# A change to a kernel

A Trainium2 kernel in Tile for eight cores. Each change is traced through the code before it is run; then its result is given, and at the end why.

## The inputs

From the reference program:

~~~python
D_MODEL = 2048
BATCH = 1
SEQ = 256
DEPTH = 1
CHUNK = 64
H_A = 8
DK_A = 128
DV_A = 128
D_A = H_A * DK_A
H_B = 8
DH_B = 128
D_B = H_B * DH_B
N_PAST_CHUNKS = 8
BAND = N_PAST_CHUNKS + 1
REL_FUTURE = CHUNK - 1
REL_PAST = 2 * CHUNK - 1
N_REL = REL_FUTURE + REL_PAST + 1
D_FF = -(-8 * D_MODEL // (3 * 256)) * 256
N_IN = 4 * D_A + 3 * D_B + 2 * D_MODEL
EPS = 1e-6
kernel_name = "hybrid_hgrn2_chunkattn_gated_block"
_drawn_inputs = setup_float32
def setup_float32(seed: int = 0) -> dict:
    key = jax.random.key(0)
    ks = jax.random.split(key, 16)
    f32 = jnp.float32
    def nrm(k, shape, scale):
        return jax.random.normal(k, shape, f32) * scale
    return {
        "x": nrm(ks[0], (BATCH, SEQ, D_MODEL), 1.0),
        "w_in": nrm(ks[1], (DEPTH, D_MODEL, N_IN), D_MODEL ** -0.5),
        "b_gate": nrm(ks[2], (DEPTH, 2 * D_MODEL), 0.02),
        "norm_mix": 1.0 + nrm(ks[3], (DEPTH, D_MODEL), 0.02),
        "norm_ffn": 1.0 + nrm(ks[4], (DEPTH, D_MODEL), 0.02),
        "hgrn_lb_logits": nrm(ks[5], (DEPTH + 1, D_A), 0.5),
        "hgrn_out_gain": 1.0 + nrm(ks[6], (DEPTH, D_A), 0.02),
        "q_gain": 1.0 + nrm(ks[7], (DEPTH, DH_B), 0.02),
        "k_gain": 1.0 + nrm(ks[8], (DEPTH, DH_B), 0.02),
        "rel_bias": nrm(ks[9], (DEPTH, H_B, N_REL), 0.1),
        "w_proj_a": nrm(ks[10], (DEPTH, D_A, D_MODEL), D_A ** -0.5),
        "w_proj_b": nrm(ks[11], (DEPTH, D_B, D_MODEL), D_B ** -0.5),
        "w_out": nrm(ks[12], (DEPTH, D_MODEL, D_MODEL), D_MODEL ** -0.5),
        "w_ffn_in": nrm(ks[13], (DEPTH, D_MODEL, 2 * D_FF), D_MODEL ** -0.5),
        "w_ffn_out": nrm(ks[14], (DEPTH, D_FF, D_MODEL), D_FF ** -0.5),
    }
def setup_float32(seed=0):
    import zlib
    import numpy as np
    out = dict(_drawn_inputs(seed))
    spreads = {}
    factors = {'b_gate': 8.0,
     'norm_mix': 5.508,
     'norm_ffn': 16.623,
     'hgrn_lb_logits': 2.881,
     'hgrn_out_gain': 7.943,
     'q_gain': 8.0,
     'k_gain': 8.0,
     'rel_bias': 24.472}
    for name, (base, spread) in spreads.items():
        noise = np.random.default_rng([zlib.crc32(name.encode()), seed]).standard_normal(out[name].shape)
        drawn = base * np.exp(spread * noise) if base else spread * noise
        out[name] = __import__('jax').numpy.asarray(drawn.astype(out[name].dtype))
    for name, factor in factors.items():
        out[name] = (out[name] * factor).astype(out[name].dtype)
    return out
def setup_inputs():
    return {k: jnp.asarray(v).astype(jnp.bfloat16) for k, v in setup_float32(0).items()}
~~~

## The kernel

This version passes the check below. Parts that the changes do not touch are left out, as marked.

~~~python
import numpy as np
import ml_dtypes
from concourse import bass, mybir
ACT = mybir.ActivationFunctionType
OP = mybir.AluOpType
BF = mybir.dt.bfloat16
F32 = mybir.dt.float32
I32 = mybir.dt.int32
AX = mybir.AxisListType
GROUPS = [list(range(8))]
EIGHT = ("core_a", "core_b", "hbm")
EPS = 1e-6
D = 2048
KT = 16
FH = 704
SYNC = mybir.DependencyInfo(mybir.DependencyClass.Sync, mybir.DependencyReason.DATA)
LEVELS = (128, 64, 32, 16, 8, 4, 2, 1)
C_ID, C_J, C_MASK, C_BLK = 0, 128, 256, 448
def input_shard_spec():
    return {
        "norm_ffn": (None, EIGHT),
        "hgrn_lb_logits": (None, EIGHT),
        "hgrn_out_gain": (None, EIGHT),
        "rel_bias": (None, EIGHT, None),
        "w_proj_a": (None, None, EIGHT),
        "w_proj_b": (None, None, EIGHT),
        "w_out": (None, None, EIGHT),
        "w_ffn_out": (None, None, EIGHT),
    }
def _constants():
    c = np.zeros((128, 576), np.float32)
    c[:, C_ID : C_ID + 128] = np.eye(128)
    c[:, C_J : C_J + 128] = np.eye(128)[::-1]
    s = (np.arange(128) % 32)[:, None]
    t = np.arange(32)[None, :]
    for j, b in enumerate((16, 8, 4, 2, 1)):
        ok = (s // (2 * b) == t // (2 * b)) & (s % (2 * b) < b) & (t % (2 * b) >= b)
        c[:, C_MASK + 32 * j : C_MASK + 32 * j + 32] = ok
    c[:, C_MASK + 160 : C_MASK + 192] = s == t
    c[:, C_BLK : C_BLK + 128] = (np.arange(128)[:, None] // 32) == (np.arange(128)[None, :] // 32)
    return c.astype(ml_dtypes.bfloat16)
def kernel(tc, ins, outs):
    nc = tc.nc
    V, S, P, T, Q = nc.vector, nc.scalar, nc.gpsimd, nc.tensor, nc.sync
    out = outs[0]
    consts = nc.inline_tensor(_constants(), name="consts_tab")
    relx = nc.dram_tensor("relx", [384], BF)
# ... lines 48 to 52 left out
    ):
        def bank(pool=psA):
            return pool.tile([128, 512], F32, name="bank", tag="bank")
        def bankb():
            return bank(psB)
        def tl(shape, dt, name, tag=None):
            return sb.tile(shape, dt, name=name, tag=tag or name)
        cst = tl([128, 576], BF, "cst")
        zid = tl([128, 384], BF, "zid")
        ones = tl([128, 1], BF, "ones")
        ident = cst[:, C_ID : C_ID + 128]
        anti = cst[:, C_J : C_J + 128]
        mask = cst[:, C_MASK : C_MASK + 192]
        blk = cst[:, C_BLK : C_BLK + 128]
        w_fq = tl([128, 2, KT, 128], BF, "w_fq", "s_fq")
        w_qk = tl([128, KT, 256], BF, "w_qk", "s_b")
        w_ig = tl([128, KT, 256], BF, "w_ig", "s_ig")
        w_v = tl([128, 1, KT, 128], BF, "w_v")
        w_g = tl([128, KT, 512], BF, "w_g", "s_g")
        w_pa = tl([128, 8, 256], BF, "w_pa")
        w_pb = tl([128, 8, 256], BF, "w_pb")
        w_o = tl([128, KT, 256], BF, "w_o")
        w_fhi = tl([128, KT, 2, 320], BF, "w_fhi")
        w_half = tl([128, KT, 2, 64], BF, "w_half", "s_half")
        w_flo = tl([128, KT, 2, 384], BF, "w_flo")
        x_own = tl([128, 2, 256], BF, "x_own")
        x_sb = tl([128, 2, D], BF, "x_sb", "s_x")
        hT = tl([128, KT, 256], BF, "hT", "s_h")
        rmix = tl([16, 128], BF, "rmix")
        rows = tl([16, 128], BF, "rows")
        gmix = tl([128, 16], F32, "gmix")
        cols = tl([128, 16], F32, "cols")
        onesf = tl([128, 256], F32, "onesf")
# ... lines 86 to 89 left out
        V.memset(ones[:], 1.0)
        V.memset(zid[:], 0.0)
        def rpow(dst, src):
            P.tensor_scalar(dst, src, EPS, None, OP.add)
            P.tensor_tensor(dst, dst, mhalf[:, 0 : src.shape[-1]], OP.pow)
        snd = [tl([128, 8, 2, 128], BF, "snd_qk", "s_y"), tl([128, 8, 2, 128], BF, "snd_ig", "s_yB")]
        for t in snd:
            V.memset(t[:], 0.0)
        order = []
        depth = [4]
        def load(dst, src, after=None):
            n = depth[0]
            i = Q.dma_start(out=dst, in_=src).ins
            for dep in ([order[-n].name] if len(order) >= n else []) + ([after.name] if after else []):
                tc.add_manual_dep(i, dep, SYNC, reason="load order")
            order.append(i)
            return i
        Q.dma_start(out=rmix[:], in_=ins["norm_mix"][0, :].rearrange("(k p) -> k p", p=128))
        Q.dma_start(out=cst[:, 0:128], in_=consts[:, 0:128])
        for h in range(2):
            for c in range(2):
                Q.dma_start(out=x_sb[:, h, 1024 * c : 1024 * c + 1024], in_=ins["x"][0, 128 * h : 128 * h + 128, 1024 * c : 1024 * c + 1024])
        tc.keep_in_program_order(S.preload_act_table_set("exp_and_others"))
        P.dma_start(out=rows[6:8], in_=ins["hgrn_lb_logits"][:, :])
        P.dma_start(out=rows[8:9], in_=ins["q_gain"][:, :])
        P.dma_start(out=rows[9:10], in_=ins["k_gain"][:, :])
        P.dma_start(out=rows[0:2], in_=ins["norm_ffn"][0, :].rearrange("(k p) -> k p", p=128))
        pid_q = nc.sync.partition_id()
        pid_p = nc.gpsimd.partition_id()
        slot_s = (nc.scalar.partition_id() % 4) * 2
        slot_v = (nc.vector.partition_id() % 4) * 2
        from_v = nc.vector.partition_id() // 2
        rel_row = tl([1, 384], BF, "rel_row")
        gain_bc = tl([128, 128], BF, "gain_bc")
        for j in range(2):
            P.dma_start(
                out=rows[2 + 2 * j : 4 + 2 * j],
                in_=ins["b_gate"][0, bass.ds(pid_p * 256 + D * j, 256)].rearrange("(k p) -> k p", p=128),
            )
        P.dma_start(out=rel_row[:, 64:255], in_=ins["rel_bias"][0, :, :])
        P.dma_start(out=cst[:, 128:576], in_=consts[:, 128:576])
        P.dma_start(out=gain_bc[:], in_=ins["hgrn_out_gain"][0, :].partition_broadcast(128))
        wi = ins["w_in"][0].rearrange("(k p) n -> p k n", p=128)
        def load_heads(dst, ty, ks, after=None):
            for k in ks:
                load(dst[:, k : k + 4], wi[:, k : k + 4, bass.ds(pid_q * 128 + 1024 * ty, 128)], after)
                after = None
        def load_pair(dst, c0):
            for k in range(0, KT, 4):
                load(dst[:, k : k + 4], wi[:, k : k + 4, bass.ds(pid_q * 256 + c0, 256)])
        def load_gates(j, ks, after=None):
            for k in ks:
                load(
                    w_g[:, k : k + 4, 256 * j : 256 * j + 256],
                    wi[:, k : k + 4, bass.ds(pid_q * 256 + 7168 + D * j, 256)],
                    after,
                )
                after = None
        K4 = range(0, KT, 4)
        load_pair(w_qk, 4096)
        load_heads(w_fq[:, 0], 1, K4)
        load_heads(w_fq[:, 1], 0, K4[:2])
        def load_proj():
            for w, nm in ((w_pb, "w_proj_b"), (w_pa, "w_proj_a")):
                for k in range(0, 8, 4):
                    load(w[:, k : k + 4], ins[nm][0].rearrange("(k p) n -> p k n", p=128)[:, k : k + 4])
        def load_out(after):
            for k in range(0, KT, 4):
                load(w_o[:, k : k + 4], ins["w_out"][0].rearrange("(k p) n -> p k n", p=128)[:, k : k + 4], after if k == 0 else None)
        wf = ins["w_ffn_in"][0].rearrange("(r e p) n -> p e r n", e=2, p=128)
        def load_ffn(hi, ks, after):
            t, c0, w = (w_fhi, 384, 320) if hi else (w_flo, 0, 384)
            n = ks.step
            for k in ks:
                for u in range(2):
                    load(t[:, k : k + n, u], wf[:, k // 8, k % 8 : k % 8 + n, bass.ds(pid_q * FH + 5632 * u + c0, w)], after)
                    after = None
        pc = bankb()
        T.matmul(pc[:, 0:16], rmix[:], ident[0:16, 0:16], start=True, stop=True)
        V.tensor_copy(gmix[:], pc[:, 0:16])
        ss = tl([128, 2], F32, "ss")
        rstd = tl([128, 2], F32, "rstd")
        junk = tl([128, D], BF, "junk", "s_E")
        diag = tl([128, 256], F32, "diag")
        R = tl([128, 256], F32, "R")
        hbg = tl([128, 4], F32, "hbg")
        lb = tl([128, 8], F32, "lb")
        qk = tl([128, 1], F32, "qk")
        G = tl([128, 256], BF, "G")
        c1, c2, c4, nc4 = (lb[:, i : i + 1] for i in (2, 3, 4, 5))
        def square(h):
            S.activation(junk[:], x_sb[:, h], ACT.Square, scale=D**-0.5, accum_out=ss[:, h : h + 1])
        for h in range(2):
            if h == 0:
                square(0)
            for g4 in range(4):
                pt = bank()
                for j in range(4):
                    k = 4 * g4 + j
                    T.matmul(pt[:, 128 * j : 128 * j + 128], x_sb[:, h, 128 * k : 128 * k + 128], ident, start=True, stop=True)
                if h == 1 and g4 % 2 == 1:
                    for j in range(4):
                        k = 4 * g4 + j
                        S.activation(hT[:, k, 128 * h : 128 * h + 128], pt[:, 128 * j : 128 * j + 128], ACT.Copy, scale=gmix[:, k : k + 1])
                else:
                    V.tensor_tensor(
                        hT[:, 4 * g4 : 4 * g4 + 4, 128 * h : 128 * h + 128],
                        pt[:].rearrange("p (k t) -> p k t", k=4),
                        gmix[:, 4 * g4 : 4 * g4 + 4].unsqueeze(2).to_broadcast([128, 4, 128]),
                        OP.mult,
                    )
        square(1)
        V.tensor_copy(zid[:, 128:256], ident)
        trow = tl([1, 128], BF, "trow")
        srow = tl([1, 128], BF, "srow")
# ... lines 205 to 207 left out
        V.memset(srow[:, 64:128], -1e30)
        V.tensor_copy(rel_row[:, 0:64], rel_row[:, 64:65].to_broadcast([1, 64]))
        V.tensor_copy(rel_row[:, 255:384], rel_row[:, 254:255].to_broadcast([1, 129]))
        rpow(rstd[:], ss[:])
        for h in range(2):
            V.tensor_scalar(diag[:, 128 * h : 128 * h + 128], ident, rstd[:, h : h + 1], None, OP.mult)
        P.dma_start(out=relx[:].rearrange("(o n) -> o n", o=1), in_=rel_row[:])
        def tables():
            T.matmul(pc[:, 16:32], rows[:], ident[0:16, 0:16], start=True, stop=True)
            V.tensor_copy(cols[:], pc[:, 16:32])
            V.tensor_tensor(lb[:, 0:1], cols[:, 7:8], cols[:, 6:7], OP.subtract)
            S.activation(lb[:, 0:1], lb[:, 0:1], ACT.Exp)
            V.tensor_tensor(qk[:], cols[:, 8:9], cols[:, 9:10], OP.mult)
            V.tensor_scalar(hbg[:], cols[:, 2:6], 0.5, None, OP.mult)
            V.tensor_scalar(lb[:, 0:1], lb[:, 0:1], 1.0, None, OP.add)
            V.tensor_scalar(qk[:], qk[:], 128.0**-0.5, None, OP.mult)
            V.reciprocal(lb[:, 1:2], lb[:, 0:1])
            V.tensor_scalar(lb[:, 2:3], lb[:, 1:2], 0.5, 0.5, OP.mult, OP.add)
            V.tensor_scalar(lb[:, 3:4], lb[:, 1:2], -0.5, 0.5, OP.mult, OP.add)
            V.tensor_scalar(lb[:, 4:5], lb[:, 1:2], -0.25, 0.25, OP.mult, OP.add)
            V.tensor_scalar(lb[:, 5:6], lb[:, 1:2], 0.25, -0.25, OP.mult, OP.add)
        def scale_rows():
            pR = bankb()
            for h in range(2):
                w = slice(128 * h, 128 * h + 128)
                T.matmul(pR[:, w], onesf[:, 0:128], diag[:, w], start=True, stop=True)
            S.copy(R[:], pR[:, 0:256])
        xfq = tl([128, 2, 256], F32, "xfq")
        th = tl([128, 2, 256], F32, "th")
        lf = tl([128, 256], F32, "lf")
        b = tl([128, 256], F32, "b")
        k_ = tl([128, 256], BF, "k_")
        q_ = tl([128, 256], BF, "q_")
        d = tl([128, 8, 256], F32, "d", "s_x")
        E_ = tl([128, 8, 256], BF, "E", "s_E")
        qke = tl([128, 16, 256], BF, "qke", "s_qk")
        qe, ke = qke[:, 0:8], qke[:, 8:16]
        natB = tl([128, 2, 256], BF, "natB")
        natI = tl([128, 2, 256], BF, "natI")
        natV = tl([128, 256], BF, "natV")
        def sides(ap, B):
            v = ap.rearrange("p (n w) -> p n w", w=2 * B)
            return v[:, :, 0:B], v[:, :, B : 2 * B]
        def level_diff(ls, p1, p2):
            for l in ls:
                B = LEVELS[l]
                bl, br = sides(b[:], B)
                dl, dr = sides(d[:, l], B)
                mid = bl[:, :, B - 1 : B].to_broadcast([128, 128 // B, B])
                (P if B in p1 else V).tensor_tensor(dl, mid, bl, OP.subtract)
                (P if B in p2 else V).tensor_tensor(dr, br, mid, OP.subtract)
        def level_mult(l0, l1):
            n = l1 - l0
            V.tensor_tensor(ke[:, l0:l1], E_[:, l0:l1], k_[:].unsqueeze(1).to_broadcast([128, n, 256]), OP.mult)
            V.tensor_tensor(qe[:, l0:l1], E_[:, l0:l1], q_[:].unsqueeze(1).to_broadcast([128, n, 256]), OP.mult)
        def project(w):
            p = [bank() for _ in range(2)]
            n = w.shape[-1]
            for k in range(KT):
                for h in range(2):
                    T.matmul(p[h][:, 0:n], hT[:, k, 128 * h : 128 * h + 128], w[:, k], start=k == 0, stop=k == KT - 1)
                if k % 4 == 3 and k < KT - 1:
                    yield
            result["nat"] = p
        def hgrn_front():
            V.tensor_tensor(xfq[:, 0], pfq[0][:, 0:256], R[:], OP.mult)
            S.activation(th[:, 0], xfq[:, 0], ACT.Tanh, scale=0.5)
            S.preload_act_table_set("natural_log_exp_and_others")
            S.activation(lf[:], th[:, 0], ACT.Ln, bias=c1, scale=c2)
            V.tensor_scalar(k_[:], th[:, 0], nc4, c4, OP.mult, OP.add)
        def hgrn_scan():
            V.tensor_tensor_scan(b[:], onesf[:], lf[:], 0.0, OP.mult, OP.add)
            level_diff(range(0, 3), (32,), (32,))
            S.preload_act_table_set("exp_and_others")
            S.activation(E_[:, 0:3], d[:, 0:3], ACT.Exp)
            V.tensor_tensor(xfq[:, 1], pfq[1][:, 0:256], R[:], OP.mult)
            S.activation(th[:, 1], xfq[:, 1], ACT.Tanh, scale=0.5)
        def hgrn_front2():
            level_diff(range(3, 8), (16, 4), (8, 2))
            V.scalar_tensor_tensor(q_[:], th[:, 1], 1.0, xfq[:, 1], OP.add, OP.mult)
            S.activation(E_[:, 3:6], d[:, 3:6], ACT.Exp)
            S.activation(E_[:, 6:8], d[:, 6:8], ACT.Exp)
        def hgrn_mid():
            for l, B in enumerate(LEVELS[:3]):
                el, er = sides(E_[:, l], B)
                V.tensor_tensor(sides(ke[:, l], B)[0], el, sides(k_[:], B)[0], OP.mult)
                V.tensor_tensor(sides(qe[:, l], B)[1], er, sides(q_[:], B)[1], OP.mult)
            level_mult(3, 6)
        anchors = {}
        result = {}
        def attention():
            s4 = tl([128, 4], F32, "s4")
            r4 = tl([128, 4], F32, "r4")
            jk = tl([128, 128], BF, "jk")
            for c in range(2):
                S.activation(jk[:], natB[:, 0, 128 * c : 128 * c + 128], ACT.Square, scale=128**-0.5, accum_out=s4[:, c : c + 1])
            kk = tl([128, 2, 128], F32, "kk")
            V.scalar_tensor_tensor(kk[:].rearrange("p h c -> p (h c)"), natB[:, 1], 1.0 / 128, natB[:, 1], OP.mult, OP.mult)
            V.reduce_sum(s4[:, 2:4], kk[:], axis=AX.X)
            rpow(r4[:], s4[:])
            yield
            qn = tl([128, 4, 128], BF, "qn")
            pt = bankb()
            for c in (2, 3, 0, 1):
                V.tensor_scalar(qn[:, c], natB[:, c // 2, 128 * (c % 2) : 128 * (c % 2) + 128], r4[:, c : c + 1], None, OP.mult)
                T.matmul(pt[:, 128 * c : 128 * c + 128], qn[:, c], ident, start=True, stop=True)
            yield
            qT = tl([128, 256], BF, "qT")
            kT = tl([128, 256], BF, "kT")
            S.copy(kT[:], pt[:, 256:512])
            S.activation(qT[:], pt[:, 0:256], ACT.Copy, scale=qk[:])
            yield
            sc = bankb()
            for h, j in ((0, 0), (1, 0), (1, 1)):
                o = sc[:, 128 * (h + j) : 128 * (h + j) + 128]
                T.matmul(o, G[:, 0:128] if j == h else G[:, 128:256], anti, start=True, stop=False)
                if j == h:
                    T.matmul(o, trow[:], srow[:], start=False, stop=False)
                T.matmul(o, qT[:, 128 * h : 128 * h + 128], kT[:, 128 * j : 128 * j + 128], start=False, stop=True)
            yield
            mx = [tl([128, 1], F32, f"mx{h}") for h in range(2)]
            sm = [tl([128, 1], F32, f"sm{h}") for h in range(2)]
            pr = [tl([128, 128 + 128 * h], BF, f"pr{h}") for h in range(2)]
            ws = [slice(0, 128), slice(128, 384)]
            for h in range(2):
                V.reduce_max(mx[h][:], sc[:, ws[h]], axis=AX.X)
                V.tensor_scalar(mx[h][:], mx[h][:], -1.0, None, OP.mult)
                S.activation(pr[h][:], sc[:, ws[h]], ACT.Exp, bias=mx[h][:], accum_out=sm[h][:])
            yield
            for h in range(2):
                V.reciprocal(sm[h][:], sm[h][:])
            for h in range(2):
                V.tensor_scalar(pr[h][:], pr[h][:], sm[h][:], None, OP.mult)
            pp = bankb()
            for c in range(3):
                T.matmul(pp[:, 128 * c : 128 * c + 128], pr[0][:] if c == 0 else pr[1][:, 128 * c - 128 : 128 * c], ident, start=True, stop=True)
            pT = tl([128, 384], BF, "pT")
            S.copy(pT[:], pp[:, 0:384])
            yield
            po = bankb()
            T.matmul(po[:, 0:128], natV[:, 0:128], pT[:, 0:128], start=True, stop=True)
            T.matmul(po[:, 128:256], natV[:, 0:128], pT[:, 128:256], start=True, stop=False)
            T.matmul(po[:, 128:256], natV[:, 128:256], pT[:, 256:384], start=False, stop=True)
            ys = tl([128, 256], BF, "ysB")
            anchors["yB"] = S.activation(ys[:], po[:, 0:256], ACT.Copy, scale=0.5).ins
            result["yB"] = ys
        sc_a = bankb()
        V.memset(sc_a[:, 0:256], 0.0)
        def hgrn_scores():
            sc = sc_a
            sd = bankb()
            T.matmul(sd[:, 384:512], ke[:, 0, 0:128], qe[:, 0, 128:256], start=True, stop=True)
            for h in range(2):
                t0 = 128 * h
                T.matmul(sc[0:64, t0 + 64 : t0 + 128], ke[:, 1, t0 : t0 + 64], qe[:, 1, t0 + 64 : t0 + 128], start=True, stop=True)
                for m in range(2):
                    s0 = t0 + 64 * m
                    T.matmul(sc[64 * m : 64 * m + 32, s0 + 32 : s0 + 64], ke[:, 2, s0 : s0 + 32], qe[:, 2, s0 + 32 : s0 + 64], start=True, stop=True)
            for h in range(2):
                for m in range(4):
                    w = slice(128 * h + 32 * m, 128 * h + 32 * m + 32)
                    for j in range(6):
                        kk = ke[:, 3 + j, w] if j < 5 else k_[:, w]
                        qq = qe[:, 3 + j, w] if j < 5 else q_[:, w]
                        c = 192 * h + 32 * j
                        T.matmul(sd[32 * m : 32 * m + 32, c : c + 32], kk, qq, start=True, stop=True)
            xT = tl([128, 128], BF, "xT")
            S.copy(xT[:], sd[:, 384:512])
            yield
            mk = tl([128, 2, 6, 32], F32, "mk")
            V.tensor_tensor(
                mk[:],
                sd[:, 0:384].rearrange("p (h j t) -> p h j t", h=2, j=6),
                mask.rearrange("p (j t) -> p j t", j=6).unsqueeze(1).to_broadcast([128, 2, 6, 32]),
                OP.mult,
            )
            red = tl([128, 2, 32], F32, "red")
            V.reduce_sum(red[:], mk[:].rearrange("p h j t -> p h t j"), axis=AX.X)
            yield
            ex = tl([128, 2, 4, 32], F32, "ex")
            for h in range(2):
                V.tensor_tensor(ex[:, h], red[:, h].unsqueeze(1).to_broadcast([128, 4, 32]), blk.rearrange("p (m t) -> p m t", m=4), OP.mult)
            sT = tl([128, 2, 128], BF, "sT")
            V.tensor_tensor(sT[:], ex[:].rearrange("p h m t -> p h (m t)"), sc[:, 0:256].rearrange("p (h t) -> p h t", h=2), OP.add)
            result["xT"], result["sT"] = xT, sT
        def hgrn_out():
            xT, sT = result["xT"], result["sT"]
            po = bankb()
            T.matmul(po[:, 0:128], sT[:, 0], natI[:, 0, 0:128], start=True, stop=True)
            T.matmul(po[:, 128:256], xT[:], natI[:, 0, 0:128], start=True, stop=False)
            T.matmul(po[:, 128:256], sT[:, 1], natI[:, 0, 128:256], start=False, stop=True)
            so = tl([128, 4], F32, "so")
            jk = tl([128, 128], BF, "jk2")
            ya = tl([128, 2, 128], BF, "ya")
            for h in range(2):
                S.activation(jk[:], po[:, 128 * h : 128 * h + 128], ACT.Square, scale=128**-0.5, accum_out=so[:, h : h + 1])
            rpow(so[:, 2:4], so[:, 0:2])
            yield
            gg = result["gg"]
            py = bankb()
            for h in range(2):
                V.scalar_tensor_tensor(ya[:, h], po[:, 128 * h : 128 * h + 128], so[:, 2 + h : 3 + h], gg[:, h], OP.mult, OP.mult)
                T.matmul(py[:, 128 * h : 128 * h + 128], ya[:, h], ident, start=True, stop=True)
            ys = tl([128, 256], BF, "ysA")
            anchors["yA"] = S.activation(ys[:], py[:, 0:256], ACT.Copy, scale=0.25).ins
            result["yA"] = ys
        def gate_a():
            gg = tl([128, 2, 128], F32, "gg")
            gv = natI[:, 1].rearrange("p (h c) -> p h c", h=2)
            S.activation(gg[:], gv, ACT.Tanh, scale=0.5)
            V.scalar_tensor_tensor(gg[:], gg[:], 1.0, gv, OP.add, OP.mult)
            V.tensor_tensor(gg[:], gg[:], gain_bc[:].unsqueeze(1).to_broadcast([128, 2, 128]), OP.mult)
            result["gg"] = gg
        def gates():
            eg = tl([128, 4, 256], F32, "eg", "s_eg")
            result["eg"] = eg
            for c in range(4):
                pg = bank()
                for k in range(KT):
                    T.matmul(pg[:, 0:256], w_g[:, k, 128 * c : 128 * c + 128], hT[:, k], start=k == 0, stop=k == KT - 1)
                    if k % 8 == 7 and k < KT - 1:
                        yield
                xg = tl([128, 256], F32, f"xg{c}", ("xfq", "th")[c % 2])
                V.tensor_tensor(xg[:], pg[:, 0:256], R[:], OP.mult)
                S.activation(eg[:, c], xg[:], ACT.Tanh, bias=hbg[:, c : c + 1], scale=0.5)
                yield
        def warm(n):
            p = bank()
            for _ in range(n):
                T.matmul(p[:, 0:384], ident, zid[:], start=True, stop=True)
        def run(gen, n):
            for _ in range(n):
                next(gen, None)
        rcv = [tl([128, 8, 2, 128], BF, "rcv_qk", "s_half"), tl([128, 8, 2, 128], BF, "rcv_ig", "s_eg")]
        pqk, pig, pv = project(w_qk), project(w_ig), project(w_v[:, 0])
        att, scores = attention(), hgrn_scores()
        with tc.collective(replica_groups=GROUPS, shared_outs=[t[:] for t in rcv], sems=2) as cc0:
            sems0 = list(cc0.sems)
            def swap(i, dst):
                p = result["nat"]
                pv = [t[:, 0:256].rearrange("p (a c) -> p a c", a=2) for t in p]
                S.activation(snd[i][:, bass.ds(slot_s, 2), 0], pv[0], ACT.Copy, scale=rstd[:, 0:1])
                anchors[f"s{i}"] = V.tensor_scalar(snd[i][:, bass.ds(slot_v, 2), 1], pv[1], rstd[:, 1:2], None, OP.mult).ins
                inc = cc0.remote_dma_broadcast_einops(rcv[i][:], snd[i][:], remote_sem=sems0[i], rearrange="R p S h f -> S p R h f")
                cc0.wait_inc(sems0[i], inc, acquire=[rcv[i][:]])
            def unpack(i, dst):
                V.tensor_copy(
                    dst[:].rearrange("p (z o) hf -> p z o hf", o=1),
                    rcv[i][:].rearrange("p (z s) h f -> p z s (h f)", z=2)[:, :, bass.ds(from_v, 1)],
                )
            def heads(i, z):
                for k in range(KT):
                    T.matmul(pfq[i][:, 0:256], w_fq[:, i, k], hT[:, k], start=k == 0, stop=k == KT - 1)
                    if z and k == 3:
                        z()
            run(pqk, 4)
            swap(0, natB)
            P.tensor_copy(x_own[:], x_sb[:, :, bass.ds(pid_p * 256, 256)])
            P.dma_start(out=G[:], in_=bass.AP(relx, 0, [[1, 128], [1, 256]]))
            load_heads(w_fq[:, 1], 0, K4[2:], anchors["s0"])
            load_pair(w_ig, 2048)
            load_heads(w_v[:, 0], 6, K4)
            load_gates(0, K4[:2])
            pfq = [bank() for _ in range(2)]
            tables()
            heads(0, scale_rows)
            hgrn_front()
            unpack(0, natB)
            run(att, 1)
            heads(1, None)
            hgrn_scan()
            run(pig, 2)
            run(att, 1)
            hgrn_front2()
            run(att, 1)
            run(pig, 2)
            hgrn_mid()
            swap(1, natI)
            level_mult(6, 8)
            load_gates(0, K4[2:], anchors["s1"])
            load_gates(1, K4)
            load_proj()
            load_out(None)
            run(att, 1)
            run(scores, 1)
            run(att, 1)
            run(pv, 4)
            for h in range(2):
                S.activation(natV[:, 128 * h : 128 * h + 128], result["nat"][h][:, 0:128], ACT.Copy, scale=rstd[:, h : h + 1])
            run(scores, 2)
        V.tensor_copy(
            natI[:].rearrange("p (z o) hf -> p z o hf", o=1),
            rcv[1][:].rearrange("p (z s) h f -> p z s (h f)", z=2)[:, :, bass.ds(from_v, 1)],
        )
        yA = tl([128, 8, 256], BF, "yA", "s_y")
        yB = tl([128, 8, 256], BF, "yB", "s_yB")
# ... lines 504 to 507 left out
        def proj(h, c):
            w = slice(128 * h, 128 * h + 128)
            pm = bank()
            for i, wt, y in ((1, w_pb, yB), (0, w_pa, yA)):
                o = pm[:, 128 * i : 128 * i + 128]
                for k in range(8):
                    T.matmul(o, wt[:, k, 128 * c : 128 * c + 128], y[:, k, w], start=k == 0, stop=k == 7)
            m2 = tl([128, 2, 128], F32, f"m2{c}")
            V.scalar_tensor_tensor(m2[:], result["eg"][:, c::2, w], 1.0, pm[:, 0:256].rearrange("p (i t) -> p i t", i=2), OP.add, OP.mult)
            ms = tl([128, 128], BF, f"ms{h}{c}")
            anchors[f"m{h}{c}"] = V.tensor_tensor(ms[:], m2[:, 0], m2[:, 1], OP.add).ins
            return ms
        w2lo = tl([128, 8, 3, 256], BF, "w2lo", "s_b")
        w2hi = tl([128, 8, 2, 256], BF, "w2hi", "s_fq")
        w2h = tl([128, 4, 256], BF, "w2h", "s_ig")
        shared = [t[:] for t in (yA, yB, sAll)]
        shared += [m[:, c] for m in mAll for c in range(2)]
        shared += [gAll[:, c, :, 128 * h : 128 * h + 128] for h in range(2) for c in range(2)]
        with tc.collective(replica_groups=GROUPS, shared_outs=shared, sems=11) as cc:
            sems = list(cc.sems)
            def gather(dst, src, pat="R p f -> S p R f"):
                sem = sems.pop(0)
                inc = cc.remote_dma_broadcast_einops(dst, src, remote_sem=sem, repeat=pat)
                cc.wait_inc(sem, inc, acquire=[dst])
            PAT3 = "R p c f -> S p R c f"
            ga, out_a = gates(), hgrn_out()
            run(ga, 2)
            run(att, 1)
            run(out_a, 1)
            gate_a()
            run(ga, 1)
            run(att, 1)
            gather(yB[:], result["yB"][:])
            run(ga, 1)
            run(out_a, 1)
            gather(yA[:], result["yA"][:])
            run(ga, 8)
            load_ffn(True, K4[:1], None)
            for h in range(2):
                for c in range(2):
                    gather(mAll[h][:, c], proj(h, c)[:])
            load_ffn(True, K4[1:2], anchors["m01"])
            def wout(h):
                gx = tl([128, 2, 128], BF, f"gx{h}")
                px = []
                for e in range(2):
                    px.append(bank())
                    o = px[e][:, 0:128]
                    T.matmul(o, x_own[:, h, 128 * e : 128 * e + 128], ident, start=True, stop=False)
                    for c in range(2):
                        for r in range(8):
                            T.matmul(o, w_o[:, 2 * r + c, 128 * e : 128 * e + 128], mAll[h][:, c, r], start=False, stop=c * r == 7)
                    anchors[f"g{h}"] = V.tensor_scalar(gx[:, e], o, cols[:, e : e + 1], None, OP.mult).ins
                    gather(gAll[:, e, :, 128 * h : 128 * h + 128], gx[:, e])
                return px
            def norm_out(h, px):
                sq = tl([128, 2, 128], BF, f"sq{h}")
                for e in range(2):
                    S.activation(sq[:, e], px[e][:, 0:128], ACT.Square)
                    V.tensor_copy(x1b[h][:, e], px[e][:, 0:128])
                for e in range(2):
                    T.matmul(pq[0:1, 128 * h : 128 * h + 128], ones[:, 0:1], sq[:, e], start=e == 0, stop=e == 1)
# ... lines 570 to 592 left out
        with tc.collective(replica_groups=GROUPS, shared_outs=shared2, sems=7) as cc:
# ... lines 594 to 597 left out
            def scale_a():
                pq = bankb()
                for h in range(2):
                    T.matmul(pq[:, h : h + 1], sAll[:, 128 * h : 128 * h + 128], onesf[0:8, 0:1], start=True, stop=True)
                V.tensor_scalar(s2[:, 0:2], pq[:, 0:2], 1.0 / D, None, OP.mult)
                rpow(s2[:, 2:4], s2[:, 0:2])
                for h in range(2):
                    V.tensor_scalar(diag2[:, 128 * h : 128 * h + 128], ident, s2[:, 2 + h : 3 + h], None, OP.mult)
            def scale_b():
                pb = bankb()
                T.matmul(pb[:, 0:256], onesf[:, 0:128], diag2[:], start=True, stop=True)
                S.copy(rb[:], pb[:, 0:256])
# ... lines 610 to 628 left out
            def ffn_lo(j):
                pgu = [bankb(), bankb()] if j % 2 == 0 else [bank(), bank()]
                for u in range(2):
                    for k in range(KT):
                        T.matmul(pgu[u][:, 0:256], w_flo[:, k, u, 128 * j : 128 * j + 128], gAll[:, k // 8, k % 8], start=k == 0, stop=k == KT - 1)
                return pgu
            def glu(dst, gv, uv, n):
                z = tl([128, 256], F32, "z")
                V.tensor_tensor(z[0:n], gv, rb[0:n], OP.mult)
                ez = tl([128, 256], F32, "ez")
                S.activation(ez[0:n], z[0:n], ACT.Tanh, scale=0.5)
                zu = tl([128, 256], F32, "zu")
                V.scalar_tensor_tensor(zu[0:n], uv, 0.5, rb[0:n], OP.mult, OP.mult)
                V.tensor_tensor(zu[0:n], zu[0:n], z[0:n], OP.mult)
                V.scalar_tensor_tensor(dst, ez[0:n], 1.0, zu[0:n], OP.add, OP.mult)
# ... lines 644 to 688 left out
~~~

## The check

Each version is built for the chip and then run in the instruction-level simulator with its race detector on. The run must end, and the outputs must be finite and agree with the reference within bounds. A version can fail by a data race, a semaphore race, a deadlock, NaN or inf, wrong values, a read of memory that it has not written, or a refusal by the build. The simulator fills memory that was never written with NaN and refuses most reads of bytes that still belong to an earlier tile. Tile gives a tile its slot at its first write; tiles of one tag take their slots in the order in which the code first writes them, while other ready work may be reordered; a deadlock over slots is found when the kernel is built.

## Change 1, to the kernel above

~~~diff
--- before.py
+++ after.py
@@ -64,10 +64,9 @@
         anti = cst[:, C_J : C_J + 128]
         mask = cst[:, C_MASK : C_MASK + 192]
         blk = cst[:, C_BLK : C_BLK + 128]
-        w_fq = tl([128, 2, KT, 128], BF, "w_fq", "s_fq")
-        w_qk = tl([128, KT, 256], BF, "w_qk", "s_b")
+        w_f = tl([128, KT, 128], BF, "w_f", "s_f")
+        w_x = tl([128, KT, 512], BF, "w_x", "s_b")
         w_ig = tl([128, KT, 256], BF, "w_ig", "s_ig")
-        w_v = tl([128, 1, KT, 128], BF, "w_v")
         w_g = tl([128, KT, 512], BF, "w_g", "s_g")
         w_pa = tl([128, 8, 256], BF, "w_pa")
         w_pb = tl([128, 8, 256], BF, "w_pb")
@@ -106,9 +105,6 @@
             return i
         Q.dma_start(out=rmix[:], in_=ins["norm_mix"][0, :].rearrange("(k p) -> k p", p=128))
         Q.dma_start(out=cst[:, 0:128], in_=consts[:, 0:128])
-        for h in range(2):
-            for c in range(2):
-                Q.dma_start(out=x_sb[:, h, 1024 * c : 1024 * c + 1024], in_=ins["x"][0, 128 * h : 128 * h + 128, 1024 * c : 1024 * c + 1024])
         tc.keep_in_program_order(S.preload_act_table_set("exp_and_others"))
         P.dma_start(out=rows[6:8], in_=ins["hgrn_lb_logits"][:, :])
         P.dma_start(out=rows[8:9], in_=ins["q_gain"][:, :])
@@ -116,9 +112,9 @@
         P.dma_start(out=rows[0:2], in_=ins["norm_ffn"][0, :].rearrange("(k p) -> k p", p=128))
         pid_q = nc.sync.partition_id()
         pid_p = nc.gpsimd.partition_id()
-        slot_s = (nc.scalar.partition_id() % 4) * 2
-        slot_v = (nc.vector.partition_id() % 4) * 2
-        from_v = nc.vector.partition_id() // 2
+        pid_s = nc.scalar.partition_id()
+        pid_v = nc.vector.partition_id()
+        col_q = (pid_q * 512 + 4096) % 7168
         rel_row = tl([1, 384], BF, "rel_row")
         gain_bc = tl([128, 128], BF, "gain_bc")
         for j in range(2):
@@ -130,13 +126,17 @@
         P.dma_start(out=cst[:, 128:576], in_=consts[:, 128:576])
         P.dma_start(out=gain_bc[:], in_=ins["hgrn_out_gain"][0, :].partition_broadcast(128))
         wi = ins["w_in"][0].rearrange("(k p) n -> p k n", p=128)
-        def load_heads(dst, ty, ks, after=None):
-            for k in ks:
-                load(dst[:, k : k + 4], wi[:, k : k + 4, bass.ds(pid_q * 128 + 1024 * ty, 128)], after)
-                after = None
-        def load_pair(dst, c0):
+        xv = ins["x"][0].rearrange("(h p) d -> p h d", p=128)
+        for c in range(4):
+            load(x_sb[:, :, 512 * c : 512 * c + 512], xv[:, :, 512 * c : 512 * c + 512])
+            load(w_x[:, 2 * c : 2 * c + 2], wi[:, 2 * c : 2 * c + 2, bass.ds(col_q, 512)])
+        for k in range(8, KT, 2):
+            load(w_x[:, k : k + 2], wi[:, k : k + 2, bass.ds(col_q, 512)])
+        for k in range(0, KT, 4):
+            load(w_f[:, k : k + 4], wi[:, k : k + 4, bass.ds(pid_q * 128 + 1024, 128)])
+        def load_ig(after):
             for k in range(0, KT, 4):
-                load(dst[:, k : k + 4], wi[:, k : k + 4, bass.ds(pid_q * 256 + c0, 256)])
+                load(w_ig[:, k : k + 4], wi[:, k : k + 4, bass.ds(pid_q * 256 + 2048, 256)], after if k == 0 else None)
         def load_gates(j, ks, after=None):
             for k in ks:
                 load(
@@ -146,9 +146,6 @@
                 )
                 after = None
         K4 = range(0, KT, 4)
-        load_pair(w_qk, 4096)
-        load_heads(w_fq[:, 0], 1, K4)
-        load_heads(w_fq[:, 1], 0, K4[:2])
         def load_proj():
             for w, nm in ((w_pb, "w_proj_b"), (w_pa, "w_proj_a")):
                 for k in range(0, 8, 4):
@@ -164,9 +161,15 @@
                 for u in range(2):
                     load(t[:, k : k + n, u], wf[:, k // 8, k % 8 : k % 8 + n, bass.ds(pid_q * FH + 5632 * u + c0, w)], after)
                     after = None
+        def warm(n):
+            p = bank()
+            for _ in range(n):
+                T.matmul(p[:, 0:384], zid[:, 0:128], zid[:], start=True, stop=True)
+        warm(8)
         pc = bankb()
         T.matmul(pc[:, 0:16], rmix[:], ident[0:16, 0:16], start=True, stop=True)
         V.tensor_copy(gmix[:], pc[:, 0:16])
+        ss8 = tl([128, 8], F32, "ss8")
         ss = tl([128, 2], F32, "ss")
         rstd = tl([128, 2], F32, "rstd")
         junk = tl([128, D], BF, "junk", "s_E")
@@ -177,28 +180,27 @@
         qk = tl([128, 1], F32, "qk")
         G = tl([128, 256], BF, "G")
         c1, c2, c4, nc4 = (lb[:, i : i + 1] for i in (2, 3, 4, 5))
-        def square(h):
-            S.activation(junk[:], x_sb[:, h], ACT.Square, scale=D**-0.5, accum_out=ss[:, h : h + 1])
-        for h in range(2):
-            if h == 0:
-                square(0)
-            for g4 in range(4):
-                pt = bank()
+        px = [bank() for _ in range(2)]
+        def project_x(ks):
+            for k in ks:
+                for h in range(2):
+                    T.matmul(px[h][:], hT[:, k, 128 * h : 128 * h + 128], w_x[:, k], start=k == 0, stop=k == KT - 1)
+        for c in range(4):
+            for h in range(2):
+                pt = bankb()
                 for j in range(4):
-                    k = 4 * g4 + j
+                    k = 4 * c + j
                     T.matmul(pt[:, 128 * j : 128 * j + 128], x_sb[:, h, 128 * k : 128 * k + 128], ident, start=True, stop=True)
-                if h == 1 and g4 % 2 == 1:
-                    for j in range(4):
-                        k = 4 * g4 + j
-                        S.activation(hT[:, k, 128 * h : 128 * h + 128], pt[:, 128 * j : 128 * j + 128], ACT.Copy, scale=gmix[:, k : k + 1])
-                else:
-                    V.tensor_tensor(
-                        hT[:, 4 * g4 : 4 * g4 + 4, 128 * h : 128 * h + 128],
-                        pt[:].rearrange("p (k t) -> p k t", k=4),
-                        gmix[:, 4 * g4 : 4 * g4 + 4].unsqueeze(2).to_broadcast([128, 4, 128]),
-                        OP.mult,
-                    )
-        square(1)
+                V.tensor_tensor(
+                    hT[:, 4 * c : 4 * c + 4, 128 * h : 128 * h + 128],
+                    pt[:].rearrange("p (k t) -> p k t", k=4),
+                    gmix[:, 4 * c : 4 * c + 4].unsqueeze(2).to_broadcast([128, 4, 128]),
+                    OP.mult,
+                )
+                i = 4 * h + c
+                S.activation(junk[:, 512 * c : 512 * c + 512], x_sb[:, h, 512 * c : 512 * c + 512], ACT.Square, scale=D**-0.5, accum_out=ss8[:, i : i + 1])
+            project_x((2 * c, 2 * c + 1))
+        V.reduce_sum(ss[:], ss8[:].rearrange("p (h c) -> p h c", h=2), axis=AX.X)
         V.tensor_copy(zid[:, 128:256], ident)
         trow = tl([1, 128], BF, "trow")
         srow = tl([1, 128], BF, "srow")
@@ -232,8 +234,10 @@
                 w = slice(128 * h, 128 * h + 128)
                 T.matmul(pR[:, w], onesf[:, 0:128], diag[:, w], start=True, stop=True)
             S.copy(R[:], pR[:, 0:256])
-        xfq = tl([128, 2, 256], F32, "xfq")
-        th = tl([128, 2, 256], F32, "th")
+        project_x(range(8, KT))
+        xf = tl([128, 256], F32, "xf")
+        th = tl([128, 256], F32, "th")
+        thq = tl([128, 256], F32, "thq")
         lf = tl([128, 256], F32, "lf")
         b = tl([128, 256], F32, "b")
         k_ = tl([128, 256], BF, "k_")
@@ -245,6 +249,7 @@
         natB = tl([128, 2, 256], BF, "natB")
         natI = tl([128, 2, 256], BF, "natI")
         natV = tl([128, 256], BF, "natV")
+        natQ = tl([128, 256], BF, "natQ")
         def sides(ap, B):
             v = ap.rearrange("p (n w) -> p n w", w=2 * B)
             return v[:, :, 0:B], v[:, :, B : 2 * B]
@@ -270,21 +275,24 @@
                     yield
             result["nat"] = p
         def hgrn_front():
-            V.tensor_tensor(xfq[:, 0], pfq[0][:, 0:256], R[:], OP.mult)
-            S.activation(th[:, 0], xfq[:, 0], ACT.Tanh, scale=0.5)
+            V.tensor_tensor(xf[:], pf[:, 0:256], R[:], OP.mult)
+            S.activation(th[:], xf[:], ACT.Tanh, scale=0.5)
             S.preload_act_table_set("natural_log_exp_and_others")
-            S.activation(lf[:], th[:, 0], ACT.Ln, bias=c1, scale=c2)
-            V.tensor_scalar(k_[:], th[:, 0], nc4, c4, OP.mult, OP.add)
+            S.activation(lf[:], th[:], ACT.Ln, bias=c1, scale=c2)
+            S.preload_act_table_set("exp_and_others")
+            V.tensor_scalar(k_[:], th[:], nc4, c4, OP.mult, OP.add)
         def hgrn_scan():
             V.tensor_tensor_scan(b[:], onesf[:], lf[:], 0.0, OP.mult, OP.add)
             level_diff(range(0, 3), (32,), (32,))
-            S.preload_act_table_set("exp_and_others")
             S.activation(E_[:, 0:3], d[:, 0:3], ACT.Exp)
-            V.tensor_tensor(xfq[:, 1], pfq[1][:, 0:256], R[:], OP.mult)
-            S.activation(th[:, 1], xfq[:, 1], ACT.Tanh, scale=0.5)
+        def hgrn_q():
+            pq = result["pq"] = bankb()
+            for h in range(2):
+                T.matmul(pq[:, 128 * h : 128 * h + 128], natQ[:, 128 * h : 128 * h + 128], ident, start=True, stop=True)
+            S.activation(thq[:], pq[:, 0:256], ACT.Tanh, scale=0.5)
         def hgrn_front2():
             level_diff(range(3, 8), (16, 4), (8, 2))
-            V.scalar_tensor_tensor(q_[:], th[:, 1], 1.0, xfq[:, 1], OP.add, OP.mult)
+            V.scalar_tensor_tensor(q_[:], thq[:], 1.0, result["pq"][:, 0:256], OP.add, OP.mult)
             S.activation(E_[:, 3:6], d[:, 3:6], ACT.Exp)
             S.activation(E_[:, 6:8], d[:, 6:8], ACT.Exp)
         def hgrn_mid():
@@ -298,12 +306,10 @@
         def attention():
             s4 = tl([128, 4], F32, "s4")
             r4 = tl([128, 4], F32, "r4")
-            jk = tl([128, 128], BF, "jk")
-            for c in range(2):
-                S.activation(jk[:], natB[:, 0, 128 * c : 128 * c + 128], ACT.Square, scale=128**-0.5, accum_out=s4[:, c : c + 1])
-            kk = tl([128, 2, 128], F32, "kk")
-            V.scalar_tensor_tensor(kk[:].rearrange("p h c -> p (h c)"), natB[:, 1], 1.0 / 128, natB[:, 1], OP.mult, OP.mult)
-            V.reduce_sum(s4[:, 2:4], kk[:], axis=AX.X)
+            kk = tl([128, 4, 128], F32, "kk")
+            nb = natB[:].rearrange("p z f -> p (z f)")
+            V.scalar_tensor_tensor(kk[:].rearrange("p h c -> p (h c)"), nb, 1.0 / 128, nb, OP.mult, OP.mult)
+            V.reduce_sum(s4[:], kk[:], axis=AX.X)
             rpow(r4[:], s4[:])
             yield
             qn = tl([128, 4, 128], BF, "qn")
@@ -419,7 +425,7 @@
             V.tensor_tensor(gg[:], gg[:], gain_bc[:].unsqueeze(1).to_broadcast([128, 2, 128]), OP.mult)
             result["gg"] = gg
         def gates():
-            eg = tl([128, 4, 256], F32, "eg", "s_eg")
+            eg = tl([128, 4, 256], F32, "eg")
             result["eg"] = eg
             for c in range(4):
                 pg = bank()
@@ -427,77 +433,70 @@
                     T.matmul(pg[:, 0:256], w_g[:, k, 128 * c : 128 * c + 128], hT[:, k], start=k == 0, stop=k == KT - 1)
                     if k % 8 == 7 and k < KT - 1:
                         yield
-                xg = tl([128, 256], F32, f"xg{c}", ("xfq", "th")[c % 2])
+                xg = tl([128, 256], F32, f"xg{c}", ("xf", "th")[c % 2])
                 V.tensor_tensor(xg[:], pg[:, 0:256], R[:], OP.mult)
                 S.activation(eg[:, c], xg[:], ACT.Tanh, bias=hbg[:, c : c + 1], scale=0.5)
                 yield
-        def warm(n):
-            p = bank()
-            for _ in range(n):
-                T.matmul(p[:, 0:384], ident, zid[:], start=True, stop=True)
         def run(gen, n):
             for _ in range(n):
                 next(gen, None)
         rcv = [tl([128, 8, 2, 128], BF, "rcv_qk", "s_half"), tl([128, 8, 2, 128], BF, "rcv_ig", "s_eg")]
-        pqk, pig, pv = project(w_qk), project(w_ig), project(w_v[:, 0])
+        pig = project(w_ig)
         att, scores = attention(), hgrn_scores()
         with tc.collective(replica_groups=GROUPS, shared_outs=[t[:] for t in rcv], sems=2) as cc0:
             sems0 = list(cc0.sems)
-            def swap(i, dst):
-                p = result["nat"]
-                pv = [t[:, 0:256].rearrange("p (a c) -> p a c", a=2) for t in p]
-                S.activation(snd[i][:, bass.ds(slot_s, 2), 0], pv[0], ACT.Copy, scale=rstd[:, 0:1])
-                anchors[f"s{i}"] = V.tensor_scalar(snd[i][:, bass.ds(slot_v, 2), 1], pv[1], rstd[:, 1:2], None, OP.mult).ins
+            def swap(i, p, n):
+                sp = [(pid_s % 2) * 4, (pid_v % 2) * 4] if n == 4 else [(pid_s % 4) * 2, (pid_v % 4) * 2]
+                pv = [t[:, 0 : 128 * n].rearrange("p (a c) -> p a c", a=n) for t in p]
+                S.activation(snd[i][:, bass.ds(sp[0], n), 0], pv[0], ACT.Copy, scale=rstd[:, 0:1])
+                anchors[f"s{i}"] = V.tensor_scalar(snd[i][:, bass.ds(sp[1], n), 1], pv[1], rstd[:, 1:2], None, OP.mult).ins
                 inc = cc0.remote_dma_broadcast_einops(rcv[i][:], snd[i][:], remote_sem=sems0[i], rearrange="R p S h f -> S p R h f")
                 cc0.wait_inc(sems0[i], inc, acquire=[rcv[i][:]])
-            def unpack(i, dst):
-                V.tensor_copy(
-                    dst[:].rearrange("p (z o) hf -> p z o hf", o=1),
-                    rcv[i][:].rearrange("p (z s) h f -> p z s (h f)", z=2)[:, :, bass.ds(from_v, 1)],
+            def unpack(eng, dst, t, n, pid):
+                eng.tensor_copy(
+                    dst.rearrange("p (z o f) -> p z o f", z=n, o=1),
+                    rcv[0][:].rearrange("p (t s) h f -> p t s (h f)", s=2)[:, t : t + n, bass.ds(pid // 4, 1)],
                 )
-            def heads(i, z):
-                for k in range(KT):
-                    T.matmul(pfq[i][:, 0:256], w_fq[:, i, k], hT[:, k], start=k == 0, stop=k == KT - 1)
-                    if z and k == 3:
-                        z()
-            run(pqk, 4)
-            swap(0, natB)
+            swap(0, px, 4)
             P.tensor_copy(x_own[:], x_sb[:, :, bass.ds(pid_p * 256, 256)])
             P.dma_start(out=G[:], in_=bass.AP(relx, 0, [[1, 128], [1, 256]]))
-            load_heads(w_fq[:, 1], 0, K4[2:], anchors["s0"])
-            load_pair(w_ig, 2048)
-            load_heads(w_v[:, 0], 6, K4)
-            load_gates(0, K4[:2])
-            pfq = [bank() for _ in range(2)]
+            load_ig(anchors["s0"])
+            load_gates(0, K4)
+            pf = bank()
             tables()
-            heads(0, scale_rows)
+            for k in range(KT):
+                T.matmul(pf[:, 0:256], w_f[:, k], hT[:, k], start=k == 0, stop=k == KT - 1)
+                if k == 7:
+                    scale_rows()
             hgrn_front()
-            unpack(0, natB)
+            unpack(V, natB[:].rearrange("p z f -> p (z f)"), 0, 2, pid_v)
             run(att, 1)
-            heads(1, None)
+            unpack(V, natQ[:], 3, 1, pid_v)
+            unpack(P, natV[:], 2, 1, pid_p)
+            run(pig, 2)
+            hgrn_q()
+            run(pig, 2)
             hgrn_scan()
-            run(pig, 2)
+            run(att, 1)
+            swap(1, result["nat"], 2)
             run(att, 1)
             hgrn_front2()
+            ga = gates()
+            run(ga, 1)
             run(att, 1)
-            run(pig, 2)
+            run(ga, 1)
             hgrn_mid()
-            swap(1, natI)
             level_mult(6, 8)
-            load_gates(0, K4[2:], anchors["s1"])
             load_gates(1, K4)
             load_proj()
             load_out(None)
-            run(att, 1)
             run(scores, 1)
             run(att, 1)
-            run(pv, 4)
-            for h in range(2):
-                S.activation(natV[:, 128 * h : 128 * h + 128], result["nat"][h][:, 0:128], ACT.Copy, scale=rstd[:, h : h + 1])
+            run(ga, 1)
             run(scores, 2)
         V.tensor_copy(
             natI[:].rearrange("p (z o) hf -> p z o hf", o=1),
-            rcv[1][:].rearrange("p (z s) h f -> p z s (h f)", z=2)[:, :, bass.ds(from_v, 1)],
+            rcv[1][:].rearrange("p (z s) h f -> p z s (h f)", z=2)[:, :, bass.ds(pid_v // 2, 1)],
         )
         yA = tl([128, 8, 256], BF, "yA", "s_y")
         yB = tl([128, 8, 256], BF, "yB", "s_yB")
@@ -518,8 +517,8 @@
             anchors[f"m{h}{c}"] = V.tensor_tensor(ms[:], m2[:, 0], m2[:, 1], OP.add).ins
             return ms
         w2lo = tl([128, 8, 3, 256], BF, "w2lo", "s_b")
-        w2hi = tl([128, 8, 2, 256], BF, "w2hi", "s_fq")
-        w2h = tl([128, 4, 256], BF, "w2h", "s_ig")
+        w2hi = tl([128, 8, 2, 256], BF, "w2hi", "s_ig")
+        w2h = tl([128, 4, 256], BF, "w2h", "s_f")
         shared = [t[:] for t in (yA, yB, sAll)]
         shared += [m[:, c] for m in mAll for c in range(2)]
         shared += [gAll[:, c, :, 128 * h : 128 * h + 128] for h in range(2) for c in range(2)]
@@ -530,8 +529,8 @@
                 inc = cc.remote_dma_broadcast_einops(dst, src, remote_sem=sem, repeat=pat)
                 cc.wait_inc(sem, inc, acquire=[dst])
             PAT3 = "R p c f -> S p R c f"
-            ga, out_a = gates(), hgrn_out()
-            run(ga, 2)
+            out_a = hgrn_out()
+            run(ga, 1)
             run(att, 1)
             run(out_a, 1)
             gate_a()
~~~

### Trace

1. The diff in order.
   - Tiles: `w_fq`, `w_qk` and `w_v` go. `w_f` (tag `s_f`, 4096 B) and `w_x` (tag `s_b`, 16384 B) come.
   - x leaves the ungated DMAs and is loaded through `load`, interleaved with `w_x`.
   - `slot_s`, `slot_v` and `from_v` become `pid_s` and `pid_v`; `col_q` is new.
   - `warm` moves up and uses `zid[:, 0:128]`.
   - `ss8` is new; the transposes move to psB; `px` accumulates in two psA banks.
   - `xf`, `th`, `thq` and `natQ` replace the halves of `xfq` and `th`; `hgrn_q` is new.
   - The q/k norms share one `kk`; `eg` gets its own tag.
   - `swap` and `unpack` are generalised, and the schedule in `cc0` is reordered.
   - `w2hi` moves to `s_ig`, `w2h` to `s_f`.

2. Are the columns right? `col_q = (pid_q * 512 + 4096) % 7168`. Core 0 gives 4096, core 3 gives 5632, core 5 gives 6656 (ending at 7168), core 6 gives 7168 % 7168 = 0, core 7 gives 512. Cores 0-1 hold q of B, 2-3 k, 4-5 v, 6-7 q of A, four heads each. The largest remainder, 7167, plus 512 stays below N_IN = 11264, so even a bound taken from the modulus alone fits. The remainder by a number that is not a power of two is a new register expression; the kernel already used `% 4` and `// 2`. The Trainium skill does not say whether 7168 is accepted, so a little doubt remains.

3. Does the exchange deliver the right head? `swap(0, px, 4)` writes slots `(pid % 2) * 4` to +3: 0-3 on even cores, 4-7 on odd ones. The slices are [128, 4, 128] on both sides, and `px` fills exactly 512 columns. Other slots hold the zeros of `V.memset(t[:], 0.0)`. Receiver r finds type t at source 2t + r // 4. `unpack` views the sources as `(t s)` with s=2 and takes `bass.ds(pid // 4, 1)`. For r = 5, t = 3 it reads source 7: columns 512-1023, heads 4-7, slot 5 being head 5. For r = 0, t = 2 it reads source 4, columns from 6144, head 0. Both match. `swap(1, ..., 2)` and the last copy with `pid_v // 2` reproduce the old pair layout.

4. Do the unpacks cover their readers? `natB` gets types 0 and 1 as 512 elements, `natQ` type 3, `natV` type 2. `natV` is written by GpSimd from SBUF to SBUF, with no PSUM operand. It follows `cc0.wait_inc(..., acquire=[rcv[i][:]])` in code, so Tile sees the access and orders it. Its first reader is stage 7 of `attention`, much later. The `rstd` factor is already applied by the sender, so dropping the old ACT copy loses nothing.

5. Is hT written before `project_x` reads it? Trip c=0 writes k 0-3 and multiplies k 0, 1. Trip c=1 writes 4-7 and reads 2, 3. Trip c=3 writes 12-15 and reads 6, 7. `project_x(range(8, KT))` follows. Every k occurs once, with start only at 0 and stop at 15. The two open groups have a bank each and the transposes use psB, so no other start clears their written bits (the rule of the Trainium skill's PSUM page). `w_x` arrives for k 0-7 in the paired loop and 8-15 in the second.

6. Are the sums of squares complete? i = 4h + c fills all eight columns of `ss8`, each scaled by 1/D through the square of `D**-0.5`. `reduce_sum` over c gives fp32 `ss[:, h]` before `rpow(rstd[:], ss[:])`. In `attention`, `natB` flattened is z, h, f, so `s4` is q0, q1, k0, k1, the order in which `r4[:, c : c + 1]` is used.

7. Is q of A in the right orientation? `natQ` is token by channel per half; the matmul with `ident` gives channel by token in 256 columns of `pq`. `thq` is tanh(0.5 q), and `q_` is (thq + 1) * pq, as before without R because `rstd` is already in. The VectorE instruction has one PSUM tensor input, which the Trainium skill's PSUM page allows.

8. Can psB lock up, its count being in unseen lines? First writes run: `pc`, eight `pt`, `sc_a`, `pR`, `pq`, attention's `pt`, `sc`, `sd`. `pc` lives until `tables()`, whose copy does not depend on `pR`. At attention's `pt` the live tiles are `sc_a`, `pq`, `pt`: three. `pt` ends with the two ACT copies; `pq` ends in `hgrn_front2`, which needs no later bank. Then `sc_a`, `sc`, `sd` make three, as in the old code. In psA, `px` ends at swap 0, `pf` at `hgrn_front`, `pig` at swap 1, and none waits on a later bank. No cycle is seen.

9. Do the generators still come out even? `pig` runs 2 + 2 = 4, which sets `result["nat"]` before `swap(1, ...)`. `att` runs five times in `cc0` (1, 2, 3, 4, 5), leaving stages 6 and 7 to the next block as before. `scores` runs 1 + 2. `ga` reads c=0 before `load_gates(1, K4)`; c=0 and 1 use columns 0-255 of `w_g`, loaded by `load_gates(0, K4)`. c=2 begins on the fifth run, after the loads for columns 256-511. `gates` needs `hbg` and `R`; `tables` and `scale_rows` precede it.

10. Do shared slots bite? `eg` is now written while `rcv_ig` still receives; its own tag separates them. `xg0` takes `xf` and `xg1` takes `th` after `hgrn_front` has finished with both, and `hgrn_front2` now reads `thq`. `w2lo` (12288 B) fits under `w_x`, `w2hi` (8192 B) fits `s_ig`, `w2h` (2048 B) fits `s_f`. `d` replaces `x_sb` after the `x_own` copy, earlier in code. Space changes by about 300 B; part of the total lies in unseen lines, so no sum is formed.

11. Can the load chain hang? Each load waits for the fourth one back. `load_ig(anchors["s0"])` waits for the VectorE write of `snd[0]`, which needs only x, `w_x`, `rmix` and constants, all issued earlier. GpSimd waits for rcv[0] at `natV` only after every core's swap 0 is issued in code, so cores do not wait in a ring. The early `warm(8)` reads `zid` after its full memset, and its output is never read.

12. Is the earlier table preload harmful? `exp_and_others` now follows Ln inside `hgrn_front`; Tanh and Exp come next. The Trainium skill says a load is put before each activation that needs one, so a reorder would cost time only.

13. Weighing: nothing fails in the printed lines. The riskiest new access is the read of `rcv[0]` by `unpack` on two engines with source 2t + pid // 4; the acquire in `wait_inc` and the head arithmetic of step 3 close it. Left over are the register remainder by 7168 and the hidden bank counts. The forecast is a pass.

Verdict before the run: it passes the check (chance of passing: 82 in 100).

### Result

The version passed the check.

## Why change 1 passed

A near version deadlocked:

~~~text
concourse.bass_interp.DeadlockException: Deadlock detected!
Tile eg_463 (needed by I-492, InstActivation from kernel.py::438) is waiting for a slot of tag 's_eg' of pool 'sb' (bufs=1); all of that tag's slots are held by rcv_ig_318.
If the tiles on a line above must be live at the same time, raise bufs= for their tag or give some of them another tag.
Core 0, ins I-572, InstTensorCopy from kernel.py::381 deadlocked waiting for instruction I-492, InstActivation from kernel.py::438 to start in instruction I-572
Core 0, ins I-581, InstActivation from kernel.py::341 deadlocked waiting for instruction I-572, InstTensorCopy from kernel.py::381 to start in instruction I-581
[cut]
~~~

From that version to this one:

~~~diff
--- before.py
+++ after.py
@@ -426,5 +426,5 @@
             result["gg"] = gg
         def gates():
-            eg = tl([128, 4, 256], F32, "eg", "s_eg")
+            eg = tl([128, 4, 256], F32, "eg")
             result["eg"] = eg
             for c in range(4):
~~~

The easiest place to break was the SBUF slot under `eg`. Change 1 starts `gates()` inside `cc0`: the second `run(ga, 1)` there finishes c=0 and makes the first write of `eg`. By then `swap(1, result["nat"], 2)` has named `rcv[1]`, and the last reader of `rcv[1]`, the `tensor_copy` into `natI`, stands only after the `with` block.

The near version kept `eg` on tag `s_eg`, shared with `rcv_ig`. Its message says that `eg_463` "is waiting for a slot of tag 's_eg'", that `bufs=1`, and that the slot is held by `rcv_ig_318`. I-492 needs that slot, I-572 waits for I-492 and I-581 for I-572. The list is cut, so how the chain reaches the `natI` copy is likely, not shown.

The line that keeps it right is `eg = tl([128, 4, 256], F32, "eg")`: the tag becomes `eg`, so its first write needs no release of `rcv_ig`. That one tag's tiles share its `bufs` slots is read from the message; that a tile takes its slot at its first write is in the check's text.

In the kernel before the change `s_eg` was shared too, but there every run of `ga` came after the `natI` copy in code. Tile finds this deadlock at build, so the near version gives no program.

On a chip. No chip run of this version is shown, and a pass in the simulator leaves that open.

The trace in hindsight. The forecast was right. Step 10 decided it: it saw that `eg` is now written while `rcv_ig` is in use and closed it with the own tag. It did not name the deadlock or the late `natI` reader that holds the slot, and step 13 ranked the `rcv[0]` read as riskier; the near run shows the slot was the tighter place. The recount of step 10's space gives 288 B, as "about 300 B" says. The result settles, for build and simulator, the two doubts of step 13: the remainder by 7168 and the bank counts, which rested on left-out lines.

To carry over. When a change moves a tile's first write earlier in the code, check every tile on its tag: with one slot, if the holder's last reader can run only after that write, the build deadlocks, and the cure is to raise `bufs=` for the tag, to give one of the tiles another tag, or to put that reader before the write.
